# A change to a kernel

A Trainium2 kernel in raw Bass. Each change is traced through the code before it is run; then its result is given, and at the end why.

## The inputs

From the reference program:

~~~python
D_MODEL = 1024
BATCH = 1
SEQ = 512
DEPTH = 1
D_MIX = D_MODEL
DA_HEADS = 4
DA_HEAD_DIM = 64
DA_V_DIM = 2 * DA_HEAD_DIM
DA_WIDTH = DA_HEADS * DA_V_DIM
RW_HEAD = 64
RW_WIDTH = D_MIX - DA_WIDTH
RW_HEADS = RW_WIDTH // RW_HEAD
DECAY_LORA = 64
AAA_LORA = 64
GATE_LORA = 128
DA_COLS = 3 * DA_WIDTH
RW_COLS = 3 * RW_WIDTH + DECAY_LORA + AAA_LORA + GATE_LORA
IN_COLS = DA_COLS + RW_COLS
ROPE_THETA = 10000.0
Q_BLOCK = 128
N_EXPERTS = 32
TOP_K = 4
D_FF = D_MODEL
SWIGLU_ALPHA = 1.702
SWIGLU_LIMIT = 7.0
MOE_BLOCK = 128
NORM_EPS = 1e-5
GN_EPS = 64e-5
kernel_name = "hybrid_diffattn_rwkv7_moe"
F32 = jnp.float32
_drawn_inputs = setup_inputs
def setup_inputs(seed: int = 0) -> dict:
    key = jax.random.key(seed)
    ks = jax.random.split(key, 32)
    L = DEPTH
    nrm = lambda k, shape, scale: jax.random.normal(k, shape, F32) * scale
    uni = lambda k, shape, lo, hi: jax.random.uniform(k, shape, F32, lo, hi)
    return {
        'x': nrm(ks[0], (BATCH, SEQ, D_MODEL), 1.0),
        'positions': jnp.broadcast_to(jnp.arange(SEQ, dtype=jnp.int32), (BATCH, SEQ)),
        'attn_norm_w': 1.0 + nrm(ks[1], (L, D_MODEL), 0.02),
        'w_in': nrm(ks[2], (L, D_MODEL, IN_COLS), D_MODEL ** -0.5),
        'shift_mu': uni(ks[3], (L, RW_COLS), 0.0, 1.0),
        'lambda_q1': nrm(ks[4], (L, DA_HEAD_DIM), 0.1),
        'lambda_k1': nrm(ks[5], (L, DA_HEAD_DIM), 0.1),
        'lambda_q2': nrm(ks[6], (L, DA_HEAD_DIM), 0.1),
        'lambda_k2': nrm(ks[7], (L, DA_HEAD_DIM), 0.1),
        'subln_w': 1.0 + nrm(ks[8], (L, DA_V_DIM), 0.02),
        'rw_w0': uni(ks[9], (L, RW_WIDTH), -6.0, 0.0),
        'rw_w2': nrm(ks[10], (L, DECAY_LORA, RW_WIDTH), 0.1 * DECAY_LORA ** -0.5),
        'rw_a0': nrm(ks[11], (L, RW_WIDTH), 0.5),
        'rw_a2': nrm(ks[12], (L, AAA_LORA, RW_WIDTH), AAA_LORA ** -0.5),
        'rw_g2': nrm(ks[13], (L, GATE_LORA, RW_WIDTH), GATE_LORA ** -0.5),
        'rw_k_k': 0.85 + nrm(ks[14], (L, RW_WIDTH), 0.02),
        'rw_k_a': 1.0 + nrm(ks[15], (L, RW_WIDTH), 0.02),
        'rw_r_k': nrm(ks[16], (L, RW_HEADS, RW_HEAD), 0.1),
        'rw_lnx_w': 1.0 + nrm(ks[17], (L, RW_WIDTH), 0.02),
        'rw_lnx_b': nrm(ks[18], (L, RW_WIDTH), 0.01),
        'w_out': nrm(ks[19], (L, D_MIX, D_MODEL), D_MIX ** -0.5),
        'ffn_norm_w': 1.0 + nrm(ks[20], (L, D_MODEL), 0.02),
        'router_w': nrm(ks[21], (L, D_MODEL, N_EXPERTS), D_MODEL ** -0.5),
        'router_b': nrm(ks[22], (L, N_EXPERTS), 0.01),
        'mlp1_w': nrm(ks[23], (L, N_EXPERTS, D_MODEL, 2 * D_FF), D_MODEL ** -0.5),
        'mlp1_b': nrm(ks[24], (L, N_EXPERTS, 2 * D_FF), 0.01),
        'mlp2_w': nrm(ks[25], (L, N_EXPERTS, D_FF, D_MODEL), D_FF ** -0.5),
        'mlp2_b': nrm(ks[26], (L, N_EXPERTS, D_MODEL), 0.01),
        'final_norm_w': 1.0 + nrm(ks[27], (D_MODEL,), 0.02),
    }
def setup_inputs(seed=0):
    import zlib
    import numpy as np
    out = dict(_drawn_inputs(seed))
    spreads = {}
    factors = {'rw_w2': 4.49,
     'rw_k_k': 3.197,
     'rw_k_a': 3.497,
     'rw_lnx_w': 3.203,
     'rw_lnx_b': 4.143,
     'mlp1_b': 8.0,
     'mlp2_b': 8.0,
     'final_norm_w': 3.118}
    for name, (base, spread) in spreads.items():
        noise = np.random.default_rng([zlib.crc32(name.encode()), seed]).standard_normal(out[name].shape)
        drawn = base * np.exp(spread * noise) if base else spread * noise
        out[name] = __import__('jax').numpy.asarray(drawn.astype(out[name].dtype))
    for name, factor in factors.items():
        out[name] = (out[name] * factor).astype(out[name].dtype)
    return out
~~~

## The kernel

This version passes the check below. Parts that the changes do not touch are left out, as marked.

~~~python
from contextlib import ExitStack
import numpy as np
import concourse.bass as bass
from concourse import mybir
F32 = mybir.dt.float32
F32R = mybir.dt.float32r
I32 = mybir.dt.int32
U32 = mybir.dt.uint32
ALU = mybir.AluOpType
ACT = mybir.ActivationFunctionType
AX = mybir.AxisListType
P = 128
D = 1024
S = 512
NT = S // P
KT = D // P
IN_TILES = 26
HEADS = 4
CH = 64
# ... lines 20 to 23 left out
LAM_INIT = 0.8 - 0.6 * 1.0
# ... lines 25 to 32 stand in the diff
PIECES = 12
DOWN = 4
# ... lines 35 to 42 stand in the diff
def constant_tables():
    p = np.arange(P)[:, None]
    c = np.arange(P)[None, :]
# ... lines 46 to 53 left out
    parts = {
# ... lines 55 to 66 left out
        "reset": np.broadcast_to(t % CH != 0, (P, S)),
        "before": p < c,
        "ones": np.ones((P, P)),
        "slot": np.broadcast_to(c, (P, P)),
# ... lines 71 to 77 stand in the diff
    }
    at, out, n = {}, [], 0
    for name, a in parts.items():
        a = np.asarray(a, np.float32)
        at[name] = (n, n + a.shape[1])
# ... lines 83 to 87 left out
        self.sem, self.names, self.next = sem, list(names), 0
# ... lines 89 to 98 left out
def build_program(nc, d, out):
    _, at = constant_tables()
    with ExitStack() as top:
        def sb(stack, name, shape, dt=F32):
            return stack.enter_context(nc.sbuf_tensor(name, shape, dt))
        def sem(name):
            return top.enter_context(nc.semaphore(name))
        psum = top.enter_context(nc.psum_tensor("psum", [P, 8, 512], F32))
        cst = sb(top, "cst", [P, d["cst"].shape[1]])
        cols = sb(top, "cols", [P, d["cols"].shape[1]])
        stat = sb(top, "stat", [P, 64])
        def con(name, a=0, b=None):
            lo, hi = at[name]
            return cst[:, lo + a:(lo + b if b is not None else hi)]
        ident = con("ident")
        def bank(n, a=0, b=512, rows=slice(0, P)):
# ... lines 115 to 122 stand in the diff
        with ExitStack() as st:
            front(nc, d, sb, sem, st, dict(cst=cst, cols=cols, stat=stat, o_t=o_t, list_dram=list_dram), con, ident, psum, bank)
        x = sb(top, "x", [P, NT, D])
        with ExitStack() as late:
            raw = sb(late, "w_pieces", [P, RAW, 2, D])
            bias = sb(late, "bias", [P, D], F32R)
# ... lines 129 to 135 stand in the diff
            with ExitStack() as st:
                experts(nc, d, sb, sem, st, g, route, con, ident, psum, bank, out)
ORDER = ([24, 25, 16, 12, 20]
         + [n for j in range(HEADS) for n in [j, 4 + j, 8 + j] + ([17 + j, 13 + j, 21 + j] if j < HEADS - 1 else [])])
# ... lines 140 to 162 left out
def front(nc, d, sb, sem, st, g, con, ident, psum, bank):
    cst, cols, stat, o_t = (g[k] for k in ("cst", "cols", "stat", "o_t"))
    s_cst_rest = sem("rest_of_cst_loaded")
    s_cst, s_cols, s_lam, s_pos = sem("cst_loaded"), sem("cols_loaded"), sem("lam_loaded"), sem("pos_loaded")
    s_x = [sem(f"x_loaded{t}") for t in range(NT)]
# ... lines 168 to 192 left out
    sg = sb(st, "sg", [P, S])
# ... lines 194 to 223 left out
    at_ = sb(st, "at", [P, S])
# ... lines 225 to 233 left out
    ang, turns, taken = qr, kro, sc[:, 0, :]
# ... lines 235 to 241 stand in the diff
    def tile_of(group, shift=1):
# ... lines 243 to 265 left out
    def _(pool):
# ... lines 267 to 276 left out
        def chain(ins):
            nonlocal step
            step += 1
            ins.then_inc(s_rope, 1)
            pool.wait_ge(s_rope, step)
# ... lines 282 to 447 left out
            nc.scalar.activation(ast[:, 28:32], ast[:, 24:28], ACT.Ln, bias=con("eps"), scale=1.0 / P).then_inc(AC.sem, AC.step("o_log"))
# ... lines 449 to 468 left out
    def _(dve):
# ... lines 470 to 507 left out
        for j in range(HEADS):
# ... lines 509 to 513 left out
            def largest(i):
# ... lines 515 to 580 left out
            def level_added(lv):
                for h in range(2):
                    dve.wait_ge(PE.sem, PE.reached(j, f"x{lv}_{h}"))
                    src = bank(2 + h).rearrange("p (t a c) -> p t a c", a=2, c=CH)
# ... lines 585 to 681 left out
    def _(pe):
# ... lines 683 to 707 left out
        for j in range(HEADS):
# ... lines 709 to 717 left out
            def scores(i):
                n = (i + 1) * P
                for c in range(2):
                    rows = slice(64 * c, 64 * c + 64)
# ... lines 722 to 860 left out
            for t in range(NT):
                for h in range(2):
                    for c in range(2):
                        rows = halves[c]
# ... lines 865 to 921 left out
            nc.tensor.matmul(bank(7), con("heads"), ysq[:], start=True, stop=True).then_inc(PE.sem, PE.step("y_sum"))
def gate_up_rows(d, e, k):
    return d["mlp1_w"][0][bass.ds(e, 1), k * P:(k + 1) * P, :].rearrange("e p n -> p (e n)")
def down_rows(d, e, q):
# ... lines 926 to 931 stand in the diff
    s_wh, s_wl, s_acc, s_x2, s_ss = sem("w_out_hi"), sem("w_out_lo"), sem("out_projected"), sem("x2_ready"), sem("x2_squared")
# ... lines 933 to 955 left out
    before, ones = counting[:, 0, :], counting[:, 1, :]
    scale = sb(st, "ffn_norm_cols", [P, KT])
    r1 = sb(st, "r1", [P, 32])
    table = o_t[:].rearrange("p k s -> p (k s)")
    at = 0
    def carve(rows, *dims):
        nonlocal at
        n = int(np.prod(dims))
        at += n
        names = "abcd"[:len(dims)]
        return table[0:rows, at - n:at].rearrange(f"p ({' '.join(names)}) -> p {' '.join(names)}",
                                                  **dict(zip(names[1:], dims[1:])))
# ... lines 968 to 971 left out
    hidden = carve(P, NT, EXPERTS)
    eg = carve(P, NT, EXPERTS)
    key = carve(P, NT, EXPERTS)
    chosen = carve(P, NT, 4, EXPERTS)
    entry = carve(P, NT, 4, 2)
    row_i = carve(P, NT, 4).bitcast(I32)
# ... lines 978 to 983 stand in the diff
    def route_sync(sp):
        for k in range(KT):
            sp.dma_start(wo[:, k, :], w_v[:, k, :]).then_inc(s_w[k], 16)
        for t in range(NT):
            sp.dma_start(x[:, t, :], d["x"][0, t * P:(t + 1) * P, :]).then_inc(s_xr, 16)
        for n in range(4):
            sp.dma_start(bias_raw[32 * n:32 * n + 32, :], d["mlp1_b"][0][:, (n // 2) * D:(n // 2 + 1) * D]).then_inc(s_bl, 16)
# ... lines 991 to 1005 left out
        nc.gpsimd.tensor_copy(before, con("before"))
# ... lines 1007 to 1019 left out
    def route_scalar(act):
# ... lines 1021 to 1053 left out
        for t in range(NT):
            last = nc.scalar.activation(eg[:, t, :], lg[:, t, :], ACT.Exp, bias=r1[:, t:t + 1])
        last.then_inc(s_exp, 1)
        g["first_split"]()
        act.wait_ge(s_gturn, 1)
# ... lines 1059 to 1065 stand in the diff
            dve.wait_ge(s_wh, k + 1)
            nc.vector.tensor_tensor(wl[:, k, :], wo[:, k, :], wh[:, k, :].bitcast(F32), ALU.subtract).then_inc(s_wl, 1)
        dve.wait_ge(s_bl, 64)
        up = bias_raw.rearrange("p (n two) -> p n two", two=2)[:, :, 1]
        nc.vector.tensor_scalar(up, up, 1.0, None, ALU.add).then_inc(s_bup, 1)
        dve.wait_ge(s_bh, 1)
        for rows in (slice(32, 64), slice(96, 128)):
            nc.vector.tensor_tensor(bias[rows, :], bias_raw[rows, :], bias[rows, :].bitcast(F32), ALU.subtract).then_inc(s_bias, 1)
        dve.wait_ge(s_dh, 1)
        rows = slice(2 * EXPERTS, 4 * EXPERTS)
# ... lines 1076 to 1079 left out
        def chain(ins):
            nonlocal n
            n += 1
            ins.then_inc(s_rt, 1)
            dve.wait_ge(s_rt, n)
# ... lines 1085 to 1126 left out
        dve.wait_ge(s_mask, 1)
# ... lines 1128 to 1136 stand in the diff
        chain(nc.vector.tensor_reduce(r1[:, 4:8], eg[:], AX.X, ALU.add))
        chain(nc.vector.reciprocal(r1[:, 8:12], r1[:, 4:8]))
        chain(nc.vector.tensor_tensor(gates[:], eg[:], r1[:, 8:12].rearrange("p (t a) -> p t a", a=1).to_broadcast([P, NT, EXPERTS]),
                                      ALU.mult))
        g["numbers"](0)
        chain(nc.vector.tensor_copy(stacked[:, :, 0:4:2, :],
                                    gates[:].rearrange("p t (a e) -> p t a e", a=1).to_broadcast([P, NT, 2, EXPERTS])))
# ... lines 1144 to 1160 stand in the diff
            nc.vector.tensor_copy(row_i[:], top8[:, :, 0:4])
            chain(nc.vector.tensor_tensor(chosen[:], by_choice(key[:]), top8[:, :, 0:4].rearrange("p t (k e) -> p t k e", e=1).to_broadcast([P, NT, 4, EXPERTS]),
                                          ALU.is_equal))
            chain(nc.vector.tensor_tensor(chosen[:], chosen[:], by_choice(gates[:]), ALU.mult))
            nc.vector.tensor_reduce(entry[:, :, :, 1], chosen[:], AX.X, ALU.add).then_inc(g["s_listed"], 1)
# ... lines 1166 to 1227 left out
    return dict(sync=route_sync, gpsimd=route_gpsimd, scalar=route_scalar, vector=route_vector, tensor=route_tensor)
def place(b, p):
# ... lines 1230 to 1234 left out
def raw_slot(b, p):
    return place(b if isinstance(b, int) else 1, p) % RAW
def raw_fills(b, p):
    if isinstance(b, int):
# ... lines 1239 to 1245 stand in the diff
    xg = sb(st, "xg", [P, D])
    xh = sb(st, "xh", [P, KT, P], F32R)
    xl = sb(st, "xl", [P, KT, P], F32R)
# ... lines 1249 to 1255 stand in the diff
    pick = sb(st, "pick_e", [P, P], F32R)
    tab = sb(st, "first_indices", [P, SUMMED, 1])
    lists = sb(st, "slot_lists_sb", [P, TURNS, 2])
# ... lines 1259 to 1265 left out
    s_sel, s_imm, s_tab, s_pick = sem("selected"), sem("index_summed"), sem("index_tabled"), sem("bias_row_picked")
# ... lines 1267 to 1273 stand in the diff
    s_blank = sem("gates_blanked")
# ... lines 1275 to 1277 left out
    s_sel31, s_wiped = sem("last_selected"), sem("sums_kept_again")
# ... lines 1279 to 1285 left out
    def up_bank(e):
        return 0 if isinstance(e, int) and e == 0 else 4
    def pairs(e):
        return psum[:, up_bank(e):up_bank(e) + 4, :].rearrange("p b (n two) -> p (b n) two", two=2)
    block = st.enter_context(nc.Block())
    def rounds(eng, run, again=None):
        run(0)
        with eng.Fori(1, ROUNDS) as r:
            flag = eng.value_load(flags[0:1, bass.ds(r, 1)])
            with eng.If(flag == 1):
                if again:
                    again(r)
# ... lines 1298 to 1319 stand in the diff
        route["sync"](sp)
        rest(0)
        with sp.Fori(1, ROUNDS) as r:
# ... lines 1323 to 1329 stand in the diff
        sp.wait_ge(s_out, NT * 16)
# ... lines 1331 to 1337 stand in the diff
        pool.wait_ge(s_z, 1)
        pool.wait_ge(g["s_kept"], 16 * (NT + 1))
        pool.sem_inc(s_stored, 1)
        pool.sem_inc(s_blank, 1)
        def gather(r, m):
            pool.wait_ge(s_tx, (r * TURNS + m) * 2 + 1)
# ... lines 1344 to 1352 left out
            nc.gpsimd.indirect_dma_start(xg[:], None, g["h2_dram"], bass.IndirectOffsetOnAxis(gath_i[:, 0:1], 0),
                                         bounds_check=S - 1, oob_is_err=False).then_inc(s_gath, 16)
# ... lines 1355 to 1361 left out
        def scatter(r, e):
# ... lines 1363 to 1365 left out
            nc.gpsimd.indirect_dma_start(sum_dram, bass.IndirectOffsetOnAxis(this_i[:, 0:1], 0), ys[:], None,
                                         compute_op=ALU.add).then_inc(s_scat, 16)
            pool.wait_ge(s_scat, (r * SCATTERED + e) * 16 + 16)
            pool.sem_inc(s_stored, 1)
        def run(r):
            def place_slots(ts):
# ... lines 1372 to 1378 stand in the diff
                pool.wait_ge(g["s_listed"], 1)
                place_slots((0, 1))
            gather(r, 2)
            if isinstance(r, int):
                place_slots((2, 3))
# ... lines 1384 to 1392 stand in the diff
                gather(r, b + 1)
                scatter(r, b - 2)
            pool.wait_ge(s_tx, (r * TURNS + EXPERTS) * 2 + 3)
            pool.sem_inc(s_part, 1)
            nc.gpsimd.dma_start(fw[:], d["final_norm_w"].to_broadcast([P, D])).then_inc(s_fw, 16)
# ... lines 1398 to 1412 left out
    def _(act):
        act.sem_inc(s_y, 1)
        act.sem_inc(s_sig, 1)
        def split(r, b, p):
            n = r * STREAM + (place(b, p) + 1)
            act.wait_ge(s_raw[raw_slot(b, p)], (r * (STREAM // RAW) + raw_fills(b, p)) * 16)
            act.wait_ge(s_used, n)
            nc.scalar.activation(hi[:, p % RING], raw[:, raw_slot(b, p)].rearrange("p r n -> p (r n)"), ACT.Copy).then_inc(s_hi, 1)
# ... lines 1421 to 1431 stand in the diff
        def y_out(r, e, b):
            act.wait_ge(s_used, r * STREAM + (place(b, DOWN - 1) + 1 + RING))
            act.wait_ge(s_this, r * SCATTERED + (e + 1))
# ... lines 1435 to 1443 stand in the diff
        route["scalar"](act)
        def steady(r, b):
            for p in range(PIECES):
                split(r, b, p)
                if p == 1:
# ... lines 1449 to 1455 stand in the diff
                    act.wait_ge(s_used, r * STREAM + (place(b, DOWN) + 1 + RING))
# ... lines 1457 to 1460 left out
        def run(r):
            if not isinstance(r, int):
                pick_bias(r, 0)
            for p in range(DOWN, PIECES):
# ... lines 1465 to 1469 left out
                if p == 8:
                    act.wait_ge(s_used, r * STREAM + (place(0, DOWN) + 1 + RING))
                    pick_bias(r, 1)
            for p in range(DOWN, PIECES):
                split(r, 1, p)
# ... lines 1475 to 1481 stand in the diff
                    x_hi(r, 1, 1)
# ... lines 1483 to 1485 left out
            with act.Fori(2, EXPERTS) as b:
                steady(r, b)
            b = EXPERTS
# ... lines 1489 to 1495 stand in the diff
            a_hi(r, b - 1, 0)
            split(r, b + 1, 1)
            split(r, b + 1, 2)
            act.wait_ge(s_used, r * STREAM + (place(b, DOWN - 1) + 1 + RING))
            a_hi(r, b - 1, 1, 3)
            split(r, b + 1, 3)
            nc.scalar.activation(y_hi[0], psum[:, 0:2, :].rearrange("p b n -> p (b n)"), ACT.Copy, scale=gate_last[0]).then_inc(s_y, 1)
# ... lines 1503 to 1517 left out
    def _(dve):
        def select(r, m):
            if m == 0 and not isinstance(r, int):
                dve.wait_ge(s_st, r * 2)
            if m == 1:
                dve.wait_ge(s_num, r + 1)
# ... lines 1524 to 1530 stand in the diff
        g["select"], g["numbers"] = select, numbers
        route["vector"](dve)
        dve.sem_inc(s_lo, RAW)
        dve.sem_inc(s_round, 1)
        dve.sem_inc(s_xl, 1)
        dve.sem_inc(s_x, 1)
        dve.sem_inc(s_act, 1)
# ... lines 1538 to 1541 left out
        def indices(r, m):
            dve.wait_ge(s_imm, r * (SUMMED - 1) + m)
            nc.vector.tensor_scalar(tab[:, m, :], bank(4, 0, 1), BIG, None, ALU.add).then_inc(s_tab, 1)
        def x_lo(r, m, q, from_bank=3):
            dve.wait_ge(s_xh, (r * TURNS + m) * 2 + (q + 1))
            x4 = xh[:, 4 * q:4 * q + 4, :].rearrange("p a b -> p (a b)")
            nc.vector.tensor_tensor(xl[:, 4 * q:4 * q + 4, :].rearrange("p a b -> p (a b)"), bank(from_bank), x4.bitcast(F32),
                                    ALU.subtract).then_inc(s_xl, 1)
        def a_lo(r, e, h, from_bank=2):
            dve.wait_ge(s_ah, (r * EXPERTS + e) * 2 + (h + 1))
# ... lines 1552 to 1571 stand in the diff
                if p == 4:
# ... lines 1573 to 1578 left out
        def run(r):
# ... lines 1580 to 1586 left out
            for p in range(DOWN, PIECES):
# ... lines 1588 to 1593 left out
                if p == 7 and isinstance(r, int):
                    g["list_slots"]()
                if p == 10:
# ... lines 1597 to 1607 stand in the diff
                    x_lo(r, 1, 1)
# ... lines 1609 to 1611 left out
            with dve.Fori(2, EXPERTS) as b:
                steady(r, b)
            b = EXPERTS
# ... lines 1615 to 1621 stand in the diff
            for p in range(DOWN - 1):
                split(r, b + 1, p)
# ... lines 1624 to 1634 stand in the diff
                                               y_hi[n].bitcast(F32), ALU.mult, ALU.subtract).then_inc(s_yl, 1)
            dve.wait_ge(s_used, r * STREAM + (place(b + 1, 0) + 1 + RING))
            y_rest(0, 0)
            y_rest(1, 4)
            def finish(n):
                t = LAST_ROWS[n]
                dve.wait_ge(s_sd, r * NT + (n + 1))
                nc.vector.reciprocal(stat[:, 48 + t:49 + t], stat[:, 44 + t:45 + t]).then_inc(s_rs, 1)
# ... lines 1643 to 1659 left out
    def _(pe):
# ... lines 1661 to 1664 left out
        def number_sum(r):
            pe.wait_ge(s_sel, r * SELECTED + 1)
            token_sum().then_inc(s_num, 1)
        g["number_sum"] = number_sum
        pe.sem_inc(s_used, RING)
        pe.sem_inc(s_tx, 1)
# ... lines 1671 to 1676 stand in the diff
        def turn_x(r, m, q, into):
            if q == 0:
                pe.wait_ge(s_gath, (r * TURNS + m) * 16 + 16)
# ... lines 1680 to 1682 left out
        def turn_a(r, e, h, into):
            if h == 0:
                pe.wait_ge(s_act, r * EXPERTS + (e + 2))
            rows = av[:, h * 512:(h + 1) * 512].rearrange("p (q i two) -> p q two i", q=2, two=2)
# ... lines 1687 to 1707 stand in the diff
                pe.wait_ge(s_x, r * EXPERTS + (b + 1))
# ... lines 1709 to 1731 stand in the diff
            for t in range(NT):
                last = nc.tensor.transpose(bank(into, t * P, t * P + P), sel[:, t, :].bitcast(F32), ident)
            last.then_inc(s_st, 1)
        def down(r, b):
            pe.wait_ge(s_y, r * EXPERTS + (b - 1))
            pe.wait_ge(s_al, (r * EXPERTS + (b - 1)) * 2)
# ... lines 1738 to 1758 stand in the diff
                    turn_x(r, b + 1, 0, 7)
                if p == 10 and act:
                    pe.wait_ge(s_al, (r * EXPERTS + b) * 2)
                    turn_x(r, b + 1, 0, 2)
                    turn_x(r, b + 1, 1, 3)
        def run(r):
# ... lines 1765 to 1767 left out
            pe.wait_ge(s_gi, r * TURNS + 1)
# ... lines 1769 to 1771 left out
            pe.wait_ge(s_tab, r * (SUMMED - 1) + 1)
# ... lines 1773 to 1779 stand in the diff
            pe.wait_ge(s_y, r * EXPERTS + (b - 1))
            pe.wait_ge(s_al, (r * EXPERTS + (b - 1)) * 2)
            down_piece(r, b, 0)
            pe.wait_ge(s_sel, r * SELECTED + SELECTED)
            pe.wait_ge(s_xl, (r * TURNS + b) * 2 + 1)
# ... lines 1785 to 1829 left out
def kernel(x, positions, attn_norm_w, w_in, shift_mu, lambda_q1, lambda_k1, lambda_q2, lambda_k2, subln_w, rw_w0, rw_w2,
# ... lines 1831 to 1838 left out
    pairs = np.stack(per_pair, 2).reshape(P, HEADS * NPAR)
# ... lines 1840 to 1858 left out
~~~

## The check

Each version is built for the chip and then run in the instruction-level simulator with its race detector on. The run must end, and the outputs must be finite and agree with the reference within bounds. A version can fail by a data race, a semaphore race, a deadlock, NaN or inf, wrong values, a read of memory that it has not written, or a refusal by the build. The simulator fills memory that was never written with NaN and refuses most reads of bytes that still belong to an earlier tile.

## Change 1, to the kernel above

~~~diff
--- before.py
+++ after.py
@@ -25,8 +25,10 @@
 E_HALF = float(np.exp(-0.5))
 EXPERTS = 32
 TURNS = EXPERTS + 1
-INDEXED = EXPERTS + 2
 SUMMED = 3
+WIDE = 2
+NARROW = 112
+LAST_COL, RANK_COLS = 3, 5
 SELECTED = SUMMED + 1
 SCATTERED = EXPERTS - 2
 LAST_ROWS = (0, 3, 1, 2)
@@ -35,8 +37,10 @@
 STREAM = EXPERTS * PIECES
 RAW = 6
 RING = 4
-SIG_MAX = float(1.0 / (1.0 + np.exp(-1.702 * 7.0)))
-ROUNDS = S // P
+ALPHA = 1.702
+SILU_MAX = float(ALPHA * 7.0 / (1.0 + np.exp(-ALPHA * 7.0)))
+ROUNDS = -(-S // NARROW)
+LIST_ROWS = ROUNDS * P * EXPERTS
 BIG = 4096.0
 NPAR = 10
 NEG = -1e30
@@ -71,7 +75,11 @@
         "token": np.arange(NT)[None, :] * P + p,
         "spare": S + p,
         "experts": np.broadcast_to(np.arange(EXPERTS)[None, :], (P, EXPERTS)),
-        "pick": (p % EXPERTS) == np.arange(TURNS)[None, :],
+        "pick": (p % EXPERTS) == 0,
+        "lane": p % EXPERTS,
+        "among": np.broadcast_to(np.where((c >= 1) & (c < EXPERTS - 2), EXPERTS - 1.0 - c, -1e6)[:, :EXPERTS], (P, EXPERTS)),
+        "to_one": np.broadcast_to(1.0 - np.arange(EXPERTS)[None, :], (P, EXPERTS)),
+        "wide_first": np.broadcast_to((P - NARROW) * (np.arange(EXPERTS)[None, :] == 0), (P, EXPERTS)),
         "sign": np.where(np.arange(P)[:, None] % 64 < 32, -1.0, 1.0),
         "eps": np.full((P, 1), NORM_EPS),
         "gn_eps": np.full((P, 1), GN_EPS),
@@ -115,8 +123,11 @@
             return psum[rows, n, a:b]
         h2_dram = nc.dram_tensor("h2_rows", (S, D), F32, kind="Internal").ap()
         sum_dram = nc.dram_tensor("sum_rows", (S + P, D), F32, kind="Internal").ap()
-        list_dram = nc.dram_tensor("slot_lists", (S * EXPERTS, 2), F32, kind="Internal").ap()
-        rank = sb(top, "rank", [P, NT, INDEXED])
+        list_dram = nc.dram_tensor("slot_lists", (LIST_ROWS, 2), F32, kind="Internal").ap()
+        rank = sb(top, "rank", [P, NT, EXPERTS])
+        rank_at = sb(top, "rank_of_place", [P, NT, RANK_COLS])
+        expert_at = sb(top, "expert_of_place", [P, EXPERTS], I32)
+        pick_at = sb(top, "pick_of_place", [P, TURNS])
         info = sb(top, "info", [P, NT, 2], F32R)
         flags = sb(top, "flags", [P, ROUNDS], I32)
         o_t = sb(top, "o_t", [P, 2 * HEADS, S])
@@ -129,7 +140,7 @@
             down_b = sb(late, "down_bias", [P, D], F32R)
             turned = sb(late, "gates_turned", [P, S], F32R)
             s_raw, s_gath = [sem(f"piece_loaded{p}") for p in range(RAW)], sem("rows_gathered")
-            g = dict(x=x, stat=stat, o_t=o_t, rank=rank, info=info, flags=flags, h2_dram=h2_dram, sum_dram=sum_dram, s_kept=sem("x2_kept"),
+            g = dict(x=x, stat=stat, o_t=o_t, rank=rank, rank_at=rank_at, expert_at=expert_at, pick_at=pick_at, s_order=sem("places_ordered"), info=info, flags=flags, h2_dram=h2_dram, sum_dram=sum_dram, s_kept=sem("x2_kept"),
                      raw=raw, bias=bias, down_b=down_b, turned=turned, s_raw=s_raw, s_gath=s_gath, list_dram=list_dram, s_listed=sem("slots_listed"), s_gates_copied=sem("gates_turned_copied"))
             with ExitStack() as st:
                 route = output_and_route(nc, d, sb, sem, st, g, con, ident, psum, bank)
@@ -235,7 +246,7 @@
     w_v = d["w_in"][0].rearrange("(k p) n -> p k n", p=P)
     x_v = d["x"][0].rearrange("(t p) c -> p t c", p=P)
     first = KT + 2
-    empty = o_t[:, 2 * HEADS - 1, 0:S // 2].rearrange("p (r w) -> p r w", w=2)
+    empty = o_t[:, 2 * HEADS - 1, 0:2 * LIST_ROWS // P].rearrange("p (r w) -> p r w", w=2)
     block = st.enter_context(nc.Block())
     def tile_bank(n):
         return bank(n % 2 if n < LEAD else 4 + n % 2)
@@ -926,6 +937,7 @@
     return d["mlp2_w"][0][bass.ds(e, 1), q * 2 * P:(q + 1) * 2 * P, :].rearrange("e (p r) n -> p (e r n)", r=2)
 def output_and_route(nc, d, sb, sem, st, g, con, ident, psum, bank):
     x, stat, o_t, rank, info, flags, raw, bias = (g[k] for k in ("x", "stat", "o_t", "rank", "info", "flags", "raw", "bias"))
+    rank_at, expert_at, pick_at = g["rank_at"], g["expert_at"], g["pick_at"]
     down_b, gates_t = g["down_b"], g["turned"]
     s_w = [sem(f"w_out_loaded{k}") for k in range(KT)]
     s_rw, s_fw, s_oh, s_ol = sem("router_loaded"), sem("ffn_norm_loaded"), sem("o_hi"), sem("o_lo")
@@ -978,6 +990,11 @@
     g["entry"], g["row_i"] = entry, row_i
     gates = carve(P, NT, EXPERTS)
     stacked = carve(P, NT, 4 * EXPERTS).rearrange("p t (c e) -> p t c e", c=4).bitcast(F32R)
+    largest = carve(P, EXPERTS)
+    only = carve(P, EXPERTS)
+    moved = carve(P, EXPERTS)
+    place_of_expert = carve(P, EXPERTS)
+    at_place = carve(P, 2, NT, EXPERTS)
     w_v = d["w_out"][0].rearrange("(k p) n -> p k n", p=P)
     def flat(t):
         return psum[:, 2 * t:2 * t + 2, :].rearrange("p b n -> p (b n)")
@@ -1059,7 +1076,7 @@
         nc.scalar.activation(gates_t[:], bank(3), ACT.Copy).then_inc(g["s_gates_copied"], 1)
     def route_vector(dve):
         nc.vector.memset(info[:].bitcast(F32), 0.0)
-        nc.vector.memset(rank[:], -1e6)
+        nc.vector.memset(pick_at[:], 0.0)
         for k in range(KT):
             dve.wait_ge(s_oh, k + 1)
             nc.vector.tensor_tensor(ol[:, k, :], o_t[:, k, :], oh[:, k, :].bitcast(F32), ALU.subtract).then_inc(s_ol, 1)
@@ -1128,9 +1145,8 @@
         chain(nc.vector.tensor_scalar(hidden[:], mask, 1e6, -1e6, ALU.mult, ALU.add))
         dve.wait_ge(s_rank, 1)
         ranks = bank(5, 0, NT * EXPERTS).rearrange("p (t e) -> p t e", e=EXPERTS)
-        nc.vector.tensor_tensor(rank[:, :, 0:EXPERTS], hidden[:], ranks, ALU.add)
-        nc.vector.tensor_tensor(rank[:, :, INDEXED - 1:INDEXED], hidden[:, :, EXPERTS - 2:EXPERTS - 1], ranks[:, :, EXPERTS - 2:EXPERTS - 1], ALU.add)
-        chain(nc.vector.memset(r1[:, 29:30], 0.0))
+        nc.vector.tensor_tensor(rank_at[:, :, 0:1], hidden[:, :, 0:1], ranks[:, :, 0:1], ALU.add)
+        chain(nc.vector.tensor_tensor(rank[:], hidden[:], ranks, ALU.add))
         g["select"](0, 0)
         dve.wait_ge(s_exp, 1)
         chain(nc.vector.tensor_tensor(eg[:], eg[:], mask, ALU.mult))
@@ -1144,17 +1160,36 @@
         nc.vector.tensor_tensor(stacked[:, :, 1:4:2, :], gates[:].rearrange("p t (a e) -> p t a e", a=1).to_broadcast([P, NT, 2, EXPERTS]),
                                 stacked[:, :, 0:4:2, :].bitcast(F32), ALU.subtract).then_inc(s_gates, 1)
         dve.wait_ge(s_gates, 1)
-        chain(nc.vector.tensor_reduce(r1[:, 20:21], bank(5, NT * EXPERTS, (NT + 1) * EXPERTS), AX.X, ALU.max))
+        counts = bank(5, NT * EXPERTS, (NT + 1) * EXPERTS)
+        def over_tokens(a):
+            return a.rearrange("p (t e) -> p t e", t=1).to_broadcast([P, NT, EXPERTS])
+        chain(nc.vector.scalar_tensor_tensor(largest[:], counts, float(EXPERTS), con("among"), ALU.mult, ALU.add))
+        chain(nc.vector.tensor_reduce(r1[:, 21:22], largest[:], AX.X, ALU.max))
+        chain(nc.vector.tensor_scalar(only[:], largest[:], r1[:, 21:22], None, ALU.is_equal))
+        chain(nc.vector.tensor_tensor_reduce(moved[:], only[:], con("experts"), 1.0, 0.0, ALU.mult, ALU.add, r1[:, 22:23]))
+        chain(nc.vector.tensor_tensor(moved[:], only[:], con("to_one"), ALU.mult))
+        chain(nc.vector.tensor_tensor(place_of_expert[:], moved[:], con("experts"), ALU.add))
+        chain(nc.vector.tensor_copy(place_of_expert[:, 1:2], r1[:, 22:23]))
+        nc.vector.tensor_scalar(gates[:], gates[:], 1.0 / ALPHA, None, ALU.mult)
+        for place in range(1, 3):
+            last = nc.vector.scalar_tensor_tensor(at_place[:, place - 1], over_tokens(place_of_expert[:]), float(place), rank[:], ALU.is_equal, ALU.mult)
+        chain(last)
+        nc.vector.tensor_copy(expert_at[:], place_of_expert[:]).then_inc(g["s_order"], 1)
+        nc.vector.tensor_scalar(pick_at[:, 0:EXPERTS], place_of_expert[:], con("lane"), None, ALU.is_equal).then_inc(g["s_order"], 1)
+        nc.vector.tensor_reduce(rank_at[:, :, 1:3].rearrange("p t n -> p n t"), at_place[:], AX.X, ALU.add)
+        nc.vector.tensor_copy(rank_at[:, :, LAST_COL:RANK_COLS], rank[:, :, EXPERTS - 2:EXPERTS])
+        chain(nc.vector.scalar_tensor_tensor(largest[:], only[:], float(NARROW - P), counts, ALU.mult, ALU.add))
+        chain(nc.vector.tensor_tensor(largest[:], largest[:], con("wide_first"), ALU.subtract))
+        chain(nc.vector.tensor_reduce(r1[:, 20:21], largest[:], AX.X, ALU.max))
         for r in range(ROUNDS):
-            last = nc.vector.tensor_scalar(flags[:, r:r + 1], r1[:, 20:21], float(P * r) if r else -1.0, None, ALU.is_gt)
+            last = nc.vector.tensor_scalar(flags[:, r:r + 1], r1[:, 20:21], float(NARROW * r) if r else -1e6, None, ALU.is_gt)
         chain(last)
         def by_choice(a):
             return a.rearrange("p t (k e) -> p t k e", k=1).to_broadcast([P, NT, 4, EXPERTS])
         def list_slots():
             chain(nc.vector.memset(entry[:], 0.0))
             nc.vector.tensor_copy(entry[:, :, :, 0], con("token").rearrange("p (t k) -> p t k", k=1).to_broadcast([P, NT, 4]))
-            chain(nc.vector.scalar_tensor_tensor(key[:], rank[:, :, 0:EXPERTS], float(EXPERTS),
-                                                 con("experts").rearrange("p (t e) -> p t e", t=1).to_broadcast([P, NT, EXPERTS]), ALU.mult, ALU.add))
+            chain(nc.vector.scalar_tensor_tensor(key[:], rank[:], float(EXPERTS), over_tokens(place_of_expert[:]), ALU.mult, ALU.add))
             for t in range(NT):
                 last = nc.vector.max(top8[:, t, :], key[:, t, :])
             chain(last)
@@ -1239,7 +1274,7 @@
         return place(b, p) // RAW + 1
     return b * (PIECES // RAW) + ((p - 2 * DOWN) // RAW + 1)
 def experts(nc, d, sb, sem, st, g, route, con, ident, psum, bank, out):
-    rank, info, flags, raw, bias, s_raw = (g[k] for k in ("rank", "info", "flags", "raw", "bias", "s_raw"))
+    rank_at, expert_at, pick_at, info, flags, raw, bias, s_raw = (g[k] for k in ("rank_at", "expert_at", "pick_at", "info", "flags", "raw", "bias", "s_raw"))
     x, stat, o_t, sum_dram, down_b, turned = (g[k] for k in ("x", "stat", "o_t", "sum_dram", "down_b", "turned"))
     hi = sb(st, "w_pieces_hi", [P, RING, 2 * D], F32R)
     lo = sb(st, "w_pieces_lo", [P, RING, 2 * D], F32R)
@@ -1249,7 +1284,7 @@
     ah = sb(st, "ah", [P, KT, P], F32R)
     al = sb(st, "al", [P, KT, P], F32R)
     uu = sb(st, "uu", [P, D])
-    sg = sb(st, "sig", [P, D])
+    sg = sb(st, "silu", [P, D])
     av = sb(st, "av", [P, D])
     ys = sb(st, "ys", [P, D])
     sel = sb(st, "sel", [P, NT, P], F32R)
@@ -1267,7 +1302,7 @@
     s_gi, s_this, s_gath = sem("gather_index_ready"), sem("scatter_index_ready"), g["s_gath"]
     s_num, s_placed, s_lists = sem("first_numbers_summed"), sem("slots_placed"), sem("slot_lists_loaded")
     s_tx, s_xh, s_xl = sem("rows_turned"), sem("x_hi"), sem("x_lo")
-    s_u, s_x, s_sig, s_act = sem("up_clipped"), sem("gate_times_up"), sem("gate_sigmoid"), sem("act_ready")
+    s_x, s_sig, s_act = sem("up_clipped"), sem("gate_silu"), sem("act_ready")
     s_ta, s_ah, s_al, s_y, s_scat = sem("act_turned"), sem("act_hi"), sem("act_lo"), sem("y_ready"), sem("rows_scattered")
     s_round, s_stored, s_part = sem("round_moved"), sem("rows_stored"), sem("dma_about_to_start")
     s_st, s_selt, s_yl, s_hot = sem("choice_turned"), sem("choice_copied"), sem("last_y_lo"), sem("last_rows_chosen")
@@ -1298,22 +1333,30 @@
                 run(r)
     @block.sync
     def _(sp):
-        def load(r, b, p):
+        def load(r, b, p, e):
             slot = raw_slot(b, p)
             sp.wait_ge(s_lo, r * STREAM + (place(b, p) + 1))
-            src = down_rows(d, b - 2, p) if p < DOWN else gate_up_rows(d, b, p - DOWN)
+            src = down_rows(d, e, p) if p < DOWN else gate_up_rows(d, e, p - DOWN)
             sp.dma_start(raw[:, slot].rearrange("p r n -> p (r n)"), src).then_inc(s_raw[slot], 16)
         def rest(r):
+            def expert(b):
+                return sp.value_load(expert_at[0:1, bass.ds(b, 1)], min_val=0, max_val=EXPERTS - 1)
             for p in range(DOWN + RAW, PIECES):
-                load(r, 0, p)
+                load(r, 0, p, 0)
+            sp.wait_ge(g["s_order"], 1)
+            e = expert(1)
             for p in range(DOWN, PIECES):
-                load(r, 1, p)
+                load(r, 1, p, e)
             with sp.Fori(2, EXPERTS) as b:
-                for p in range(PIECES):
-                    load(r, b, p)
+                e = expert(b - 2)
+                for p in range(DOWN):
+                    load(r, b, p, e)
+                e = expert(b)
+                for p in range(DOWN, PIECES):
+                    load(r, b, p, e)
             for b in (EXPERTS, EXPERTS + 1):
                 for p in range(DOWN):
-                    load(r, b, p)
+                    load(r, b, p, b - 2)
             for n, t in enumerate(LAST_ROWS):
                 sp.wait_ge(s_o, r * NT + (n + 1))
                 sp.dma_start(out[0, t * P:(t + 1) * P, :], final[t][:]).then_inc(s_out, 16)
@@ -1323,7 +1366,7 @@
             flag = sp.value_load(flags[0:1, bass.ds(r, 1)])
             with sp.If(flag == 1):
                 for p in range(DOWN, DOWN + RAW):
-                    load(r, 0, p)
+                    load(r, 0, p, 0)
                 rest(r)
                 sp.wait_ge(s_out, (r * NT + NT) * 16)
                 sp.sem_inc(s_part, 1)
@@ -1331,7 +1374,8 @@
     @block.gpsimd
     def _(pool):
         def zero_rows():
-            nc.gpsimd.memset(lists[:, EXPERTS, :], BIG)
+            nc.gpsimd.memset(lists[:, :, 0:1], BIG)
+            nc.gpsimd.memset(lists[:, :, 1:2], 0.0)
             nc.gpsimd.memset(xg[:], 0.0).then_inc(s_z, 1)
         g["zero_rows"] = zero_rows
         route["gpsimd"](pool)
@@ -1372,7 +1416,7 @@
                 for t in ts:
                     for k in range(4):
                         nc.gpsimd.indirect_dma_start(g["list_dram"], bass.IndirectOffsetOnAxis(g["row_i"][:, t, k:k + 1], 0), g["entry"][:, t, k, :], None,
-                                                     bounds_check=S * EXPERTS - 1, oob_is_err=False).then_inc(s_placed, 16)
+                                                     bounds_check=LIST_ROWS - 1, oob_is_err=False).then_inc(s_placed, 16)
             gather(r, 0)
             gather(r, 1)
             if isinstance(r, int):
@@ -1384,9 +1428,10 @@
                 pool.wait_ge(s_placed, 16 * NT * 4)
             else:
                 pool.sem_inc(s_part, 1)
-            nc.gpsimd.dma_start(lists[:, 0:EXPERTS, :], g["list_dram"].rearrange("(r s e) w -> r s e w", s=P, e=EXPERTS)[bass.ds(r, 1)].rearrange(
-                "a s e w -> (a s) e w")).then_inc(s_lists, 16)
-            pool.wait_ge(s_lists, r * 16 + 16)
+            rows = g["list_dram"].rearrange("(s e) w -> s e w", e=EXPERTS)
+            nc.gpsimd.dma_start(lists[:, 0:WIDE, :], rows[bass.ds(r * P, P), 0:WIDE, :]).then_inc(s_lists, 16)
+            nc.gpsimd.dma_start(lists[0:NARROW, WIDE:EXPERTS, :], rows[bass.ds(r * NARROW, NARROW), WIDE:EXPERTS, :]).then_inc(s_lists, 16)
+            pool.wait_ge(s_lists, r * 32 + 32)
             pool.sem_inc(s_part, 1)
             with pool.Fori(2, EXPERTS) as b:
                 prepare(r, b - 2)
@@ -1421,11 +1466,10 @@
         def x_hi(r, m, q, from_bank=3):
             act.wait_ge(s_tx, (r * TURNS + m) * 2 + (q + 2))
             nc.scalar.activation(xh[:, 4 * q:4 * q + 4, :].rearrange("p a b -> p (a b)"), bank(from_bank), ACT.Copy).then_inc(s_xh, 1)
-        def sigmoid(r, e, b, p):
+        def silu(r, e, b, p):
             act.wait_ge(s_used, r * STREAM + (place(b, p) + 1 + RING))
             act.wait_ge(s_act, r * EXPERTS + (e + 1))
-            act.wait_ge(s_x, r * EXPERTS + (e + 2))
-            nc.scalar.activation(sg[:], pairs(e)[:, :, 0], ACT.Sigmoid, scale=1.702).then_inc(s_sig, 1)
+            nc.scalar.activation(sg[:], pairs(e)[:, :, 0], ACT.Silu, scale=ALPHA).then_inc(s_sig, 1)
         def a_hi(r, e, h, from_bank=2):
             act.wait_ge(s_ta, (r * EXPERTS + e) * 2 + (h + 2))
             nc.scalar.activation(ah[:, 4 * h:4 * h + 4, :].rearrange("p a b -> p (a b)"), bank(from_bank), ACT.Copy).then_inc(s_ah, 1)
@@ -1435,9 +1479,12 @@
             act.wait_ge(s_stored, r * SCATTERED + (e + 1))
             nc.scalar.activation(ys[:], psum[:, 0:2, :].rearrange("p b n -> p (b n)"), ACT.Copy, scale=this_g[:, 0:1]).then_inc(s_y, 1)
         def pick_bias(r, m):
-            nc.scalar.activation(pick[:], con("pick")[:, bass.ds(m, 1)].to_broadcast([P, P]), ACT.Copy).then_inc(s_pick, 1)
+            if not isinstance(m, int) or m:
+                act.wait_ge(g["s_order"], 2)
+            column = con("pick") if isinstance(m, int) and not m else pick_at[:, bass.ds(m, 1)]
+            nc.scalar.activation(pick[:], column.to_broadcast([P, P]), ACT.Copy).then_inc(s_pick, 1)
         def first_split():
-            nc.scalar.activation(stat[:, 54:55], con("eps"), ACT.Sigmoid)
+            nc.scalar.activation(stat[:, 54:55], con("eps"), ACT.Silu)
             pick_bias(0, 0)
             split(0, 0, DOWN)
         g["first_split"] = first_split
@@ -1449,7 +1496,7 @@
                     x_hi(r, b, 0, 2)
                 if p == 4:
                     x_hi(r, b, 1)
-                    sigmoid(r, b - 1, b - 1, PIECES - 1)
+                    silu(r, b - 1, b - 1, PIECES - 1)
                 if p == 7:
                     y_out(r, b - 2, b)
                 if p == 8:
@@ -1475,7 +1522,7 @@
                 if p == 5:
                     x_hi(r, 1, 0, 7)
                 if p == 7:
-                    sigmoid(r, 0, 0, PIECES - 1)
+                    silu(r, 0, 0, PIECES - 1)
                 if p == 8:
                     act.wait_ge(s_used, r * STREAM + (place(1, DOWN) + 1 + RING))
                     pick_bias(r, 2)
@@ -1489,7 +1536,7 @@
             for p in range(DOWN):
                 split(r, b, p)
             act.sem_inc(s_xh, 2)
-            sigmoid(r, b - 1, b - 1, PIECES - 1)
+            silu(r, b - 1, b - 1, PIECES - 1)
             split(r, b + 1, 0)
             act.wait_ge(s_st, r * 2 + 1)
             nc.scalar.activation(sel_t[0], bank(3), ACT.Copy).then_inc(s_selt, 1)
@@ -1524,7 +1571,7 @@
             if m > 1:
                 dve.wait_ge(s_imm, r * (SUMMED - 1) + min(m, SUMMED) - 1)
             nc.vector.tensor_tensor(sel[:], con("slot").rearrange("p (a n) -> p a n", a=1).to_broadcast([P, NT, P]),
-                                    rank[:, :, m:m + 1].to_broadcast([P, NT, P]), ALU.is_equal).then_inc(s_sel, 1)
+                                    rank_at[:, :, m:m + 1].to_broadcast([P, NT, P]), ALU.is_equal).then_inc(s_sel, 1)
         def numbers(r):
             dve.wait_ge(s_num, r + 1)
             nc.vector.tensor_scalar(gath_i[:], bank(4, 0, 1), BIG, None, ALU.add).then_inc(s_gi, 1)
@@ -1552,20 +1599,18 @@
             a4 = ah[:, 4 * h:4 * h + 4, :].rearrange("p a b -> p (a b)")
             nc.vector.tensor_tensor(al[:, 4 * h:4 * h + 4, :].rearrange("p a b -> p (a b)"), bank(from_bank), a4.bitcast(F32),
                                     ALU.subtract).then_inc(s_al, 1)
-        def gate_up(r, e, b, p):
+        def clip_up(r, e, b, p):
             dve.wait_ge(s_used, r * STREAM + (place(b, p) + 1 + RING))
-            nc.vector.tensor_scalar(uu[:], pairs(e)[:, :, 1], 8.0, -6.0, ALU.min, ALU.max).then_inc(s_u, 1)
-            dve.wait_ge(s_u, r * EXPERTS + (e + 1))
-            nc.vector.scalar_tensor_tensor(uu[:], pairs(e)[:, :, 0], 7.0, uu[:], ALU.min, ALU.mult).then_inc(s_x, 1)
+            nc.vector.tensor_scalar(uu[:], pairs(e)[:, :, 1], 8.0, -6.0, ALU.min, ALU.max).then_inc(s_x, 1)
         def activate(r, e):
             dve.wait_ge(s_x, r * EXPERTS + (e + 2))
             dve.wait_ge(s_sig, r * EXPERTS + (e + 2))
             dve.wait_ge(s_ta, (r * EXPERTS + e) * 2 + 1)
-            nc.vector.scalar_tensor_tensor(av[:], sg[:], SIG_MAX, uu[:], ALU.min, ALU.mult).then_inc(s_act, 1)
+            nc.vector.scalar_tensor_tensor(av[:], sg[:], SILU_MAX, uu[:], ALU.min, ALU.mult).then_inc(s_act, 1)
         def steady(r, b):
             for p in range(PIECES):
                 if p == 3:
-                    gate_up(r, b - 1, b - 1, PIECES - 1)
+                    clip_up(r, b - 1, b - 1, PIECES - 1)
                 split(r, b, p)
                 if p == 1:
                     x_lo(r, b, 0, 2)
@@ -1597,11 +1642,11 @@
                     indices(r, 2)
             for p in range(DOWN, PIECES):
                 if p == 7:
-                    gate_up(r, 0, 0, PIECES - 1)
+                    clip_up(r, 0, 0, PIECES - 1)
                 split(r, 1, p)
                 if p == 5:
                     x_lo(r, 1, 0, 7)
-                    select(r, INDEXED - 1)
+                    select(r, LAST_COL)
                 if p == 7:
                     activate(r, 0)
                 if p == 8:
@@ -1615,7 +1660,7 @@
             for p in range(DOWN - 1):
                 split(r, b, p)
             dve.sem_inc(s_xl, 2)
-            gate_up(r, b - 1, b - 1, PIECES - 1)
+            clip_up(r, b - 1, b - 1, PIECES - 1)
             activate(r, b - 1)
             split(r, b, DOWN - 1)
             a_lo(r, b - 1, 0)
@@ -1624,11 +1669,12 @@
                 if p == 0:
                     dve.wait_ge(s_st, r * 2 + 1)
                     nc.vector.tensor_tensor(sel[:], con("slot").rearrange("p (a n) -> p a n", a=1).to_broadcast([P, NT, P]),
-                                            rank[:, :, b - 1:b].to_broadcast([P, NT, P]), ALU.is_equal).then_inc(s_sel31, 1)
+                                            rank_at[:, :, LAST_COL + 1:RANK_COLS].to_broadcast([P, NT, P]), ALU.is_equal).then_inc(s_sel31, 1)
             a_lo(r, b - 1, 1, 3)
             split(r, b + 1, DOWN - 1)
             dve.wait_ge(s_sel31, r + 1)
-            nc.vector.tensor_scalar(rank[:], rank[:], float(-P), None, ALU.add).then_inc(s_round, 1)
+            nc.vector.tensor_scalar(rank_at[:, :, 0:WIDE], rank_at[:, :, 0:WIDE], float(-P), None, ALU.add)
+            nc.vector.tensor_scalar(rank_at[:, :, WIDE:RANK_COLS], rank_at[:, :, WIDE:RANK_COLS], float(-NARROW), None, ALU.add).then_inc(s_round, 1)
             def y_rest(n, first):
                 dve.wait_ge(s_y, r * EXPERTS + (EXPERTS + n))
                 nc.vector.scalar_tensor_tensor(y_lo[n], psum[:, first:first + 2, :].rearrange("p b n -> p (b n)"), gate_last[n],
@@ -1671,6 +1717,8 @@
         route["tensor"](pe)
         pe.wait_ge(s_z, 1)
         pe.sem_inc(s_ta, 1)
+        def first(b):
+            return isinstance(b, int) and b < 2
         def index_sum(r, m):
             pe.wait_ge(s_sel, r * SELECTED + (m + 1))
             token_sum().then_inc(s_imm, 1)
@@ -1687,21 +1735,26 @@
             for k in range(4):
                 last = nc.tensor.transpose(bank(into, k * P, k * P + P), rows[:, k // 2, k % 2, :], ident)
             last.then_inc(s_ta, 1)
+        def width(b):
+            return P if isinstance(b, int) and b < WIDE else NARROW
+        def rows_of(n, width):
+            return bank(n, 0, 512, slice(0, width))
         def up_piece(r, b, p):
+            m, at = width(b), up_bank(b)
             n, k = r * STREAM + (place(b, p) + 1), p - DOWN
             pe.wait_ge(s_hi, n)
             for a in (xh, xl):
-                if a is xl and isinstance(b, int) and p in (DOWN, 8):
+                if a is xl and first(b) and p in (DOWN, 8):
                     pe.wait_ge(s_xl, (r * TURNS + b) * 2 + (2 if p == DOWN else 3))
                 for c in range(4):
-                    nc.tensor.matmul(bank(up_bank(b) + c), a[:, k, :], hi[:, p % RING, c * 512:(c + 1) * 512], start=False, stop=False)
+                    nc.tensor.matmul(rows_of(at + c, m), a[:, k, 0:m], hi[:, p % RING, c * 512:(c + 1) * 512], start=False, stop=False)
             pe.wait_ge(s_lo, n + RAW)
             for c in range(4):
-                last = nc.tensor.matmul(bank(up_bank(b) + c), xh[:, k, :], lo[:, p % RING, c * 512:(c + 1) * 512], start=False, stop=k == KT - 1)
+                last = nc.tensor.matmul(rows_of(at + c, m), xh[:, k, 0:m], lo[:, p % RING, c * 512:(c + 1) * 512], start=False, stop=k == KT - 1)
             last.then_inc(s_used, 1)
         def up_bias(r, b):
             pe.wait_ge(s_pick, r * TURNS + (b + 1))
-            if isinstance(b, int) and b == 1:
+            if first(b) and b == 1:
                 pe.wait_ge(s_xh, (r * TURNS + 1) * 2 + 1)
                 pe.wait_ge(s_xl, (r * TURNS + 1) * 2 + 2)
             else:
@@ -1709,23 +1762,24 @@
                 pe.wait_ge(s_sig, r * EXPERTS + (b + 1))
             for c in range(2):
                 for half, rows in enumerate((slice(0, 64), slice(64, 128))):
-                    nc.tensor.matmul(bank(up_bank(b) + 2 * half + c), pick[rows, :], bias[rows, c * 512:(c + 1) * 512], start=True, stop=False)
-            if isinstance(b, int):
+                    nc.tensor.matmul(rows_of(up_bank(b) + 2 * half + c, width(b)), pick[rows, 0:width(b)], bias[rows, c * 512:(c + 1) * 512], start=True, stop=False)
+            if first(b):
                 pe.wait_ge(s_xh, (r * TURNS + b) * 2 + 1)
             else:
                 pe.wait_ge(s_xl, (r * TURNS + b) * 2 + 3)
         def down_piece(r, b, p, into=0):
+            m = width(b - 2)
             n = r * STREAM + (place(b, p) + 1)
             pe.wait_ge(s_hi, n)
             for r2 in range(2):
                 for a in (ah, al):
                     for c in range(2):
-                        nc.tensor.matmul(bank(into + c), a[:, 2 * p + r2, :], hi[:, p % RING, r2 * D + c * 512:r2 * D + (c + 1) * 512],
+                        nc.tensor.matmul(rows_of(into + c, m), a[:, 2 * p + r2, 0:m], hi[:, p % RING, r2 * D + c * 512:r2 * D + (c + 1) * 512],
                                          start=p == 0 and r2 == 0 and a is ah, stop=False)
             pe.wait_ge(s_lo, n + RAW)
             for r2 in range(2):
                 for c in range(2):
-                    last = nc.tensor.matmul(bank(into + c), ah[:, 2 * p + r2, :], lo[:, p % RING, r2 * D + c * 512:r2 * D + (c + 1) * 512],
+                    last = nc.tensor.matmul(rows_of(into + c, m), ah[:, 2 * p + r2, 0:m], lo[:, p % RING, r2 * D + c * 512:r2 * D + (c + 1) * 512],
                                             start=False, stop=p == DOWN - 1 and r2 == 1)
             last.then_inc(s_used, 1)
         def turn_choice(into):
@@ -1738,21 +1792,21 @@
             for p in range(DOWN):
                 down_piece(r, b, p)
         def up(r, b, act):
-            first = isinstance(b, int)
+            early = first(b)
             if isinstance(b, int) and b == 0 and isinstance(r, int):
                 pe.wait_ge(g["s_gates_copied"], 1)
             up_bias(r, b)
             for p in range(DOWN, PIECES):
-                if p == 8 and first:
+                if p == 8 and early:
                     pe.wait_ge(s_xh, (r * TURNS + b) * 2 + 2)
                 up_piece(r, b, p)
-                if p == 6 and first and act:
+                if p == 6 and early and act:
                     pe.wait_ge(s_x, r * EXPERTS + 2)
                     pe.wait_ge(s_sig, r * EXPERTS + 2)
                     turn_x(r, b, 1, 3)
-                if p == (7 if first else 5) and act:
+                if p == (7 if early else 5) and act:
                     turn_a(r, b - 1, 0, 2)
-                    turn_a(r, b - 1, 1, 1 if first else 3)
+                    turn_a(r, b - 1, 1, 1 if early else 3)
                 if p == 6 and not act:
                     index_sum(r, 2)
                 if p == 9 and not act:
@@ -1773,7 +1827,10 @@
             up(r, 0, False)
             pe.wait_ge(s_tab, r * (SUMMED - 1) + 2)
             up(r, 1, True)
-            with pe.Fori(2, EXPERTS) as b:
+            for b in range(2, 2 + WIDE):
+                down(r, b)
+                up(r, b, True)
+            with pe.Fori(2 + WIDE, EXPERTS) as b:
                 down(r, b)
                 up(r, b, True)
             b = EXPERTS
~~~

### Trace

1. The hunks in order.
- Constants: `INDEXED` goes. `WIDE=2`, `NARROW=112`, `ROUNDS=-(-512//112)=5` and `LIST_ROWS=5*128*32=20480` arrive, with `SILU_MAX`.
- Tables: `pick` becomes one column; `lane`, `among`, `to_one`, `wide_first` are new.
- Buffers: `rank` is [P,4,32]; `rank_at`, `expert_at`, `pick_at` are new. `empty` covers 320 columns.
- Routing: five carves, a swap of expert 1 with the fullest expert, gates divided by ALPHA, new flags, keys by place.
- Sync: weight loads indexed by `expert_at`, behind `s_order`.
- Pool: `lists` is blanked and loaded by two DMAs.
- Scalar: Silu replaces Sigmoid, its wait on `s_x` goes, `pick_bias` reads `pick_at`.
- Vector: `clip_up` replaces `gate_up`; `s_u` goes; the round step is split in two.
- Tensor: matmuls of width 112 for places from 2; two trips are unrolled.

2. Is the swap a permutation? `largest = 32*count + among`, where `among` is 31-c for c in 1..29 and -1e6 elsewhere. The values 2..30 are distinct and below 32, so exactly one X wins. The reduction with `con("experts")` gives X in `r1[:,22:23]`. `moved` is 1-X at X, so `place_of_expert[X]=1`, and then column 1 receives X. With X=1, the value is 1 both times. Each step is chained. The map is its own inverse, so one array serves as expert-of-place and place-of-expert.

3. Does the bias pick agree? `pick_at[p,m] = (place_of_expert[m] == p%32)` selects the row of the expert at place m. Column 32 stays 0 from the memset, as the old column did because p%32 is never 32. Place 0 uses `con("pick")`, and later ones wait for `s_order` 2, the increment on the `pick_at` write itself.

4. Can SP and DVE lock each other? `rest(0)` loads expert 0 pieces 10 and 11, then waits `s_order` 1. The loads before it need `s_lo`, whose first RAW units DVE gives after `route["vector"](dve)`, and `s_order` is given inside that call. ACT waits for 2 at `pick_bias(r,1)`, during expert 0. From `counts` on, nothing in the printed routing block between the new lines waits on either of them; the earlier `dve.wait_ge(s_exp, 1)` needs only an increment that ACT gives before its own wait for `s_order`. The loop loads down pieces with `expert(b-2)` and up pieces with `expert(b)`: b=2 takes places 0 and 2, b=31 takes 29 and 31. The tail loads 30 and 31 directly, and X never exceeds 29.

5. `counts` in bank 5 is read again later in the block. Could PE have overwritten it? Expert 1's start=True into banks 4 to 7 lies behind `pe.wait_ge(s_tab, ... + 2)`, and DVE gives `s_tab` only in `run`. Part of the first turning is left out (lines 1765 to 1771), but DVE already read these counts after `numbers(0)` before the change. No printed access collides.

6. The rank columns: `rank_at[:,:,0]` is expert 0, columns 1 and 2 are the reduced products for places 1 and 2, and 3 and 4 are experts 30 and 31. In a product only one element is nonzero, so the sum is that rank or about -1e6. `select` takes 0, 1, 2 and `LAST_COL=3`; the last choice takes column 4. Each round, columns 0:2 lose 128 and 2:5 lose 112. `s_round` is on the second subtraction, behind the first on DVE's strict FIFO.

7. Rounds: the flag value is the maximum of count-16 for the two wide experts and count for the rest. At r=1, count-16>112 is count>128, exact for wide. At r=2, wide count>240 enters a round early, which is harmless. A count of 512 needs r=4, which covers 448 to 559.

8. The lists: key is rank*32+place, at most 511*32+31=16383, inside 20480. Wide rows of r=4 run to 640 and narrow to 560, both within 640 rows. `empty` gives 160 rows on 128 partitions, which is 20480. Two DMAs add 32 and the wait is `r*32+32`, the full total, so early completions of one cannot stand for the other. `s_z` sits on the later memset, and each GpSimd core takes instructions in order, so the blanking is finished before the DMAs.

9. Rows 112 to 127 at a narrow place: who wrote them? Banks 4 to 7 got 128 rows from expert 1. Banks 0 and 1 got them from `down(r,2)` and `down(r,3)`, where `width(b-2)` is 128; the unrolled trips preserve this. Operands are cut to `0:m`. Later reads see finite stale values, multiplied by gate 0 from the blanked lists. In the last choice, a rank of 112 to 127 matches a row whose gate is 0, then returns next round as 0 to 15. The lines that form the scatter index and `gate_last` are left out.

10. Does start=True at 112 rows clear enough? The Trainium skill's PSUM page gives whole 32-row quadrants, hence all four. For b=2 and 3, `first(b)` is false, so they take the branch of the steady trips. `place(2,p)` in lines 1230 to 1234 is left out; the passing epilogue already uses integer b=32.

11. The arithmetic: silu(ALPHA*g) is ALPHA*g*sigmoid(ALPHA*g). Capping at `SILU_MAX` equals clipping g at 7, since silu rises there and is lower for smaller g. The list gates carry 1/ALPHA. `stacked`, for the down bias, is finished (`s_gates`) before the scaling.

12. Carves: the printed ones come to 1584 words plus 384 new, against 4096; four lines are left out. New fixed SBUF is well under 1 KiB.

13. The removed `act.wait_ge(s_x, ...)` went with which hazard? `silu` reads `pairs(e)[:,:,0]`, and `clip_up` reads `pairs(e)[:,:,1]`: the same four banks, all partitions. Both wait for the same `s_used`. Take steady b=10: DVE reaches `clip_up(9)` before its split p=3. ACT reaches `silu` after split p=4, which needs only piece (10,0) used, hence DVE's split 0. `s_act` there counts the previous expert. Nothing orders the pair.

14. Is that a fault? Two reads of disjoint words are no byte race, and `sg` and `uu` are separate. PE waits for both `s_x` and `s_sig` before reusing the banks, and `activate` waits for both. The Trainium skill's PSUM page, however, counts ScalarE and VectorE reads of one bank and quadrant as a collision on silicon. Whether the simulator's detector counts two reads is shown by nothing printed. The old wait protected no data, which hints that it stood there for this rule.

15. Weighing: permutation, ranks, lists, rounds, widths and counts all close. The riskiest new access is ACT's Silu read beside DVE's clip. As data it is closed by PE's waits on `s_x` and `s_sig`; as a bank conflict it stays open. The forecast is a pass, with a PSUM bank conflict as the leading alternative.

Verdict before the run: it passes the check (chance of passing: 62 in 100).

### Result

The version failed with a data race.

~~~text
PsumBankConflict: PSUM bank conflict (core 0): Activation READ(psum) and the earlier DVE READ(psum) both use PSUM bank 0, partitions 0-31, and nothing orders them: the earlier instruction is DVE instruction #504 and engine Activation is only synchronized with DVE instructions through #498.
Prior Instruction I-6397 : DVE TensorScalarPtr wait:S[piece_used]>=12 out=[dt.float32@uu_set:[[1024, 128], [1, 1024]]] in=[dt.float32@psum_set+1:[[4096, 128], [2, 1024]], 8, -6] op0=AluOpType.min reverse0=False op1=AluOpType.max reverse1=False apply_transpose=False is_tensor_scalar_addr=False is_scalar_tensor_tensor=False is_tensor_tensor_scan=False negate_second_output=False  update:S[up_clipped]++1
Current Instruction I-5523 : ACT Activation wait:S[act_ready]>=1 out=[dt.float32@silu_set:[[1024, 128], [1, 1024]]] in=[dt.float32@psum_set:[[4096, 128], [2, 1024]], 0, 1.702, 0] func=ActivationFunctionType.Silu  update:S[gate_silu]++1
~~~

## Trying a fix

Steps 13 and 14 found this: clip_up(0) is DVE #504, waiting `piece_used` >= 12, and silu(0), waiting `act_ready` >= 1, is ordered only through #498. Both read banks 0 to 3. The deleted `s_x` wait kept them apart; `silu` must wait for that count again.

~~~diff
--- before.py
+++ after.py
@@ -1470,4 +1470,5 @@
             act.wait_ge(s_used, r * STREAM + (place(b, p) + 1 + RING))
             act.wait_ge(s_act, r * EXPERTS + (e + 1))
+            act.wait_ge(s_x, r * EXPERTS + (e + 2))
             nc.scalar.activation(sg[:], pairs(e)[:, :, 0], ACT.Silu, scale=ALPHA).then_inc(s_sig, 1)
         def a_hi(r, e, h, from_bank=2):
~~~

`s_x` starts each round sequence at 1 and `clip_up` adds one per expert, so e + 2 is reached only after that expert's clip has read the banks. All calls of `silu` are covered. The clip waits only on `s_used`, and in program order needs no later ACT work, so no cycle appears. What remains is a fault the early stop hid: the narrow rows, the list loads or the swapped places in later experts and rounds. Chance of passing: 80 in 100.

The patched version passed the check.

The run confirms that the restored wait removes the conflict and that no later fault was hidden on the paths it took, in the simulator only, as the patched version was not run on a chip. The patch cures the fault. It gives up the overlap of the two reads and the change's removal of this one wait. "`s_x` starts each round sequence at 1" is inexact: the increment is given once, so round r starts at r * 32 + 1. No other printed place needs mending.

## Why change 1 failed

The deciding rule is in the Trainium skill's PSUM page: two engines on one bank and quadrant collide, reads against reads included, whether or not they touch the same columns. In the passing kernel `s_x` was incremented by the second DVE read of `gate_up`, so ACT's wait put both DVE reads before the Sigmoid.

A chip would be harmed when the reads overlap: `PSUM_COLLISION` and mostly wrong read data. Here that is not run.

The trace in hindsight. Step 13 found the pair of reads and showed for b=10 that nothing orders it. Step 14 named the rule but left its effect open: "Whether the simulator's detector counts two reads is shown by nothing printed." That was true of the printed text, and the message now shows that the detector does. The PSUM page states that ScalarE-read with VectorE-read raises the error on 20 of 20 executes, with disjoint columns of the bank too. "Two reads of disjoint words are no byte race" therefore did not settle the case.

Step 15 then forecast a pass with a known unordered pair open, against step 14's hint that the deleted wait "stood there for this rule".

Step 13 traced only b=10, whose reads are in banks 4 to 7. The first meeting is e=0 in bank 0, where ACT's printed wait on `s_act` is already met. The carve total of 1584 plus 384 words in step 12 and the flag thresholds in step 7 recount correctly, and the patched version passed with both unchanged.

To carry over. When a rewrite removes a cross-engine wait because the data dependency behind it is gone, check whether two of TensorE, ScalarE and VectorE still touch the same PSUM bank and quadrant with nothing else to order them. Two reads of disjoint columns need ordering as well.
